# A change to a kernel

A Trainium2 kernel in Tile. Each change is traced through the code before it is run; then its result is given, and at the end why.

## The inputs

From the reference program:

~~~python
D_MODEL = 1024
BATCH = 1
SEQ = 1024
DEPTH = 1
CHUNK = 64
CONV_CH = D_MODEL // 2
CONV_WIDTH = 31
RET_HEADS = 8
RET_DV = (D_MODEL // 2) // RET_HEADS
RET_DK = RET_DV // 2
D_MIX = CONV_CH + RET_HEADS * RET_DV
N_MEM = 256
XATTN_HEADS = 4
XATTN_HEAD_DIM = D_MODEL // XATTN_HEADS
D_FF = 4 * D_MODEL
ROPE_BASE = 10000.0
EPS = 1e-6
IN_SPLITS = (CONV_CH, CONV_CH, RET_HEADS * RET_DK, RET_HEADS * RET_DK, RET_HEADS * RET_DV, RET_HEADS * RET_DV)
D_IN = sum(IN_SPLITS)
GRID_W = 64
CTX_LEN = 256
N_HEADS = 8
N_KV_HEADS = 2
HEAD_DIM = 64
GQA_GROUP = N_HEADS // N_KV_HEADS
ATT_WIDTH = N_HEADS * HEAD_DIM
KV_WIDTH = N_KV_HEADS * HEAD_DIM
CONV_WIDTH_2 = D_MODEL - ATT_WIDTH
CONV_GROUPS = 8
CONV_K = 3
WINDOW = 128
BLOCK = 128
ROPE_THETA = 10000.0
N_EXPERTS = 16
EC_CAPACITY_FACTOR = 2
D_EXPERT = 1024
IN_WIDTH = ATT_WIDTH + 2 * KV_WIDTH + 3 * CONV_WIDTH_2
_drawn_inputs = setup_inputs
def setup_inputs(seed=0):
    out = dict(first_inputs(seed))
    for name, value in second_inputs(seed + 1).items():
        if name != "x":
            out[name + "_2"] = value
    return out
def setup_inputs(seed=0):
    import zlib
    import numpy as np
    out = dict(_drawn_inputs(seed))
    spreads = {}
    factors = {'norm_mix_w': 2.868,
     'conv_b': 3.204,
     'conv_ln_w': 5.297,
     'conv_ln_b': 6.616,
     'ret_gn_w': 6.232,
     'norm_xattn_w': 8.0,
     'norm_mem_w': 8.0,
     'norm_mlp_w': 3.073,
     'ctx_2': 3.867,
     'b_ada_2': 4.615,
     'sink_2': 8.0,
     'g_ffn_2': 3.066}
    for name, (base, spread) in spreads.items():
        noise = np.random.default_rng([zlib.crc32(name.encode()), seed]).standard_normal(out[name].shape)
        drawn = base * np.exp(spread * noise) if base else spread * noise
        out[name] = __import__('jax').numpy.asarray(drawn.astype(out[name].dtype))
    for name, factor in factors.items():
        out[name] = (out[name] * factor).astype(out[name].dtype)
    return out
~~~

## The kernel

This version passes the check below. Parts that the changes do not touch are left out, as marked.

~~~python
import math
from contextlib import ExitStack
import numpy as np
import concourse.bass as bass
import concourse.tile as tile
from concourse import mybir
from concourse._compat import with_exitstack
F32 = mybir.dt.float32
F32R = mybir.dt.float32r
BF = mybir.dt.bfloat16
I32 = mybir.dt.int32
U32 = mybir.dt.uint32
AF = mybir.ActivationFunctionType
OP = mybir.AluOpType
AX = mybir.AxisListType
EPS = 1e-6
MLP_CHUNKS = [2, 2] + [4] * 7
D = 1024
S = 1024
HALF = 512
NEG = -1.0e30
INV_FREQ = [1.0, 0.5623413324356079, 0.3162277638912201, 0.17782793939113617,
# ... lines 23 to 27 left out
def tile_kernel(ctx: ExitStack, tc: tile.TileContext, d, out, stop=None, dbg=None):
    nc = tc.nc
    pe, act, dve, pool = nc.tensor, nc.scalar, nc.vector, nc.gpsimd
    cst = ctx.enter_context(tc.tile_pool(name="cst", bufs=1))
    sb = ctx.enter_context(tc.tile_pool(name="sb", bufs=1))
    psum = ExitStack()
    ps = [psum.enter_context(tc.tile_pool(name="psA", bufs=1, space=bass.MemoryType.PSUM))]
    def new_psum(name):
        psum.close()
        ps[0] = psum.enter_context(tc.tile_pool(name=name, bufs=1, space=bass.MemoryType.PSUM))
    ctx.callback(psum.close)
    dr = ctx.enter_context(tc.tile_pool(name="dr", bufs=1, space=bass.MemoryType.DRAM))
    cnt = [0]
    def nm(s):
        cnt[0] += 1
        return f"{s}_{cnt[0]}"
    def R(i, shape, dt=F32, name="r"):
        return sb.tile(shape, dt, tag=f"R{i}", bufs=1, name=nm(name))
    def T(i, shape, dt=F32, name="t"):
        return sb.tile(shape, dt, tag=f"T{i}", bufs=1, name=nm(name))
    def B(i, name="b"):
        return ps[0].tile([128, 512], F32, tag=f"B{i}", bufs=1, name=nm(name))
    class Ring:
        def __init__(self, items):
            self.items, self.n = list(items), 0
        def __call__(self):
            self.n += 1
            return self.items[(self.n - 1) % len(self.items)]
    tn = {}
    def tiny(shape, role=None, ring=32):
        n = tn.get(role, 0)
        tn[role] = n + 1
        return sb.tile(shape, F32, tag=f"y{role or ''}{n % ring}", bufs=1, name=nm("y"))
    ident = cst.tile([128, 128], F32, name="ident")
    with tc.high_priority(offset=4500):
        nc.sync.dma_start(ident, d["ident"])
    small = cst.tile([128, 216], F32, name="small")
    with tc.high_priority(offset=4000):
        nc.sync.dma_start(small, d["small"])
    kc = cst.tile([128, 40], F32, name="kc")
# ... lines 68 to 79 left out
    def bcast(t, src, n):
        nc.sync.dma_start(t, bass.AP(tensor=src.tensor, offset=src.offset, ap=[[0, 128], [1, n]]))
        return t
    def bc(i, src, n=1024):
        return bcast(R(i, [128, n], name="bc"), src, n)
    def split(hi, lo, src):
        act.activation(hi, src, AF.Copy)
        dve.tensor_sub(lo, src, hi.bitcast(F32))
    raw_ring = [Ring([("raw", i) for i in range(3)])]
    w_ring = [Ring(range(5))]
    def raw_unit(src):
        pre, i = raw_ring[0]()
        raw = sb.tile([128, 1024], F32, tag=f"{pre}{i}", bufs=1, name=nm("raw"))
        nc.sync.dma_start(raw, src)
        return raw
    def wunits(src, i0, n, ahead=1500):
        res = []
        with tc.high_priority(offset=ahead):
            for u in range(i0, i0 + n):
                raw = raw_unit(src[u])
                w = sb.tile([128, 2, 1024], F32R, tag=f"W{w_ring[0]()}", bufs=1, name=nm("w"))
                split(w[:, 0, :], w[:, 1, :], raw)
                res.append(w)
        return res
    def mm3(out_, l, r, first, last):
        pe.matmul(out_, l[0], r[0], start=first, stop=False)
        pe.matmul(out_, l[0], r[1], start=False, stop=False)
        pe.matmul(out_, l[1], r[0], start=False, stop=last)
    def tm_part(p, lhs, units, k0, first, last):
        n = 2 * len(units)
        for k in range(n):
            w = units[k // 2]
            o = (k % 2) * 512
            mm3(p, lhs(k0 + k), (w[:, 0, o:o + 512], w[:, 1, o:o + 512]), first and k == 0, last and k == n - 1)
    def tm_block(p, lhs, units):
        tm_part(p, lhs, units, 0, True, True)
    def fm_block(p, unit, rhs, n=512):
        for k in range(8):
            mm3(p[:, :n], (unit[:, 0, k * 128:(k + 1) * 128], unit[:, 1, k * 128:(k + 1) * 128]),
                rhs(k), k == 0, k == 7)
    def rsqrt_of(ss, scale, n=1, eps=EPS):
        v = tiny([128, n])
        dve.tensor_scalar(v, ss, scale, eps, op0=OP.mult, op1=OP.add)
        s = tiny([128, n])
        act.activation(s, v, AF.Sqrt)
        r = tiny([128, n])
        dve.reciprocal(r, s)
        a = tiny([128, n])
        dve.tensor_mul(a, r, r)
        dve.tensor_mul(a, a, v)
        dve.tensor_scalar(a, a, -0.5, 1.5, op0=OP.mult, op1=OP.add)
        r2 = tiny([128, n])
        dve.tensor_mul(r2, r, a)
        return r2
    junk = cst.tile([128, 1024], BF, name="junk")
    def sumsq(x):
        ss = tiny([128, 1])
        act.activation(junk, x, AF.Square, accum_out=ss)
        return ss
    def row_rstd(x):
        return rsqrt_of(sumsq(x), 1.0 / D)
    def unit_rows(x):
        dve.tensor_scalar(x, x, row_rstd(x), None, op0=OP.mult)
        return x
    def scaled(dst, x, r, gain):
        dve.scalar_tensor_tensor(dst, x, r, gain, op0=OP.mult, op1=OP.mult)
        return dst
    tmod = Ring([4, 5, 7])
    def evac_split(hi, lo, p, gain=None, shift=None):
        if gain is None:
            act.activation(hi, p, AF.Copy)
            dve.tensor_sub(lo, p, hi.bitcast(F32))
        elif shift is None:
            act.activation(hi, p, AF.Copy, scale=gain)
            dve.scalar_tensor_tensor(lo, p, gain, hi.bitcast(F32), op0=OP.mult, op1=OP.subtract)
        else:
            n = p.shape[-1]
            f = T(tmod(), [128, n], name="mod")
            act.activation(f, p, AF.Identity, scale=gain, bias=shift)
            dve.tensor_copy(hi, f)
            dve.tensor_sub(lo, f, hi.bitcast(F32))
    def col(c, k):
        return None if c is None else c[:, k:k + 1]
    def to_fm(xs, regs, banks, name="hT", gain=None, shift=None):
        res = []
        for k, reg in enumerate(regs):
            p = B(banks(), "ptT")
            for j, x in enumerate(xs):
                pe.transpose(p[:, j * 128:(j + 1) * 128], x[:, k * 128:(k + 1) * 128], ident)
            h = R(reg, [128, 2, 512], F32R, name=name)
            evac_split(h[:, 0, :], h[:, 1, :], p, col(gain, k), col(shift, k))
            res.append(h)
        return res
    def fm_pairs(xs, regs, banks, gain, shift=None):
        res = []
        for kp in range(4):
            p = B(banks(), "ptP")
            for kk in range(2):
                for j, x in enumerate(xs):
                    o = kk * 256 + j * 128
                    k = 2 * kp + kk
                    pe.transpose(p[:, o:o + 128], x[:, k * 128:(k + 1) * 128], ident)
            h = R(regs[kp], [128, 2, 2, 256], F32R, name="hP")
            p3 = p.rearrange("p (k n) -> p k n", k=2)
            for kk in range(2):
                k = 2 * kp + kk
                evac_split(h[:, kk, 0, :], h[:, kk, 1, :], p3[:, kk, :], col(gain, k), col(shift, k))
            res.append(h)
        return res
    def pair_rhs(hP, sl):
        def f(k):
            h = hP[k // 2]
            return (h[:, k % 2, 0, sl], h[:, k % 2, 1, sl])
        return f
    def fm_one(x, regs, banks, parts=(0, 1), res=None, gain=None, shift=None):
        res = {} if res is None else res
        for kp in parts:
            p = B(banks(), "pt1")
            for kk in range(4):
                k = 4 * kp + kk
                pe.transpose(p[:, kk * 128:(kk + 1) * 128], x[:, k * 128:(k + 1) * 128], ident)
            h = R(regs[kp], [128, 2, 512], F32R, name="x1T")
            if gain is None:
                evac_split(h[:, 0, :], h[:, 1, :], p)
            else:
                f = T(tmod(), [128, 512], name="mod")
                for kk in range(4):
                    k, cs_ = 4 * kp + kk, rows(kk)
                    act.activation(f[:, cs_], p[:, cs_], AF.Identity, scale=col(gain, k), bias=col(shift, k))
                dve.tensor_copy(h[:, 0, :], f)
                dve.tensor_sub(h[:, 1, :], f, h[:, 0, :].bitcast(F32))
            res[kp] = h
        def f(k):
            h = res[k // 4]
            o = (k % 4) * 128
            return (h[:, 0, o:o + 128], h[:, 1, o:o + 128])
        return f, res
    def tile_of(hT, t):
        half, j = divmod(t, 4)
        def f(k):
            h = hT[half][k]
            return (h[:, 0, j * 128:(j + 1) * 128], h[:, 1, j * 128:(j + 1) * 128])
        return f
    def half_of(hT, half):
        def f(k):
            h = hT[half][k]
            return (h[:, 0, :], h[:, 1, :])
        return f
    def rows(t, n=1):
        return slice(t * 128, (t + n) * 128)
    def dbg_store(name, ap, src):
        if dbg is not None and name in dbg:
            nc.gpsimd.dma_start(dbg[name][ap], src)
    def load(t, src):
        nc.sync.dma_start(t, src)
        return t
    def store(dst, t):
        nc.sync.dma_start(dst, t)
    def dram(shape, name, dt=F32):
        return dr.tile(shape, dt, name=name)
    H = {0: list(range(0, 8)), 1: list(range(8, 16))}
# ... lines 241 to 244 left out
    for half in range(2):
        with tc.high_priority(offset=4000 if half == 0 else 0):
            xs = [load(R([17, 18, 19, 20, 24, 25, 26, 27][half * 4 + j], [128, 1024], name="x"), x_d[rows(half * 4 + j), :])
                  for j in range(4)]
            hT[half] = to_fm([unit_rows(x) for x in xs], H[half], pt, gain=g_in)
    xs = [unit_rows(load(R(28 + j, [128, 1024], name="mem"), d["mem"][rows(j), :])) for j in range(2)]
    memT = fm_pairs(xs, [16, 22, 23, 32], pt, g_mem)
    pos_i = cst.tile([128, 8], I32, name="pos_i")
    load(pos_i, d["positions"])
    posf = cst.tile([128, 8], F32, name="posf")
# ... lines 255 to 259 left out
    TWO_PI = 2 * math.pi
# ... lines 261 to 263 left out
    MAGIC = 12582912.0
    def turns(k, a, unit):
        dve.tensor_scalar(k, a, 1.0 / (TWO_PI * unit), MAGIC, op0=OP.mult, op1=OP.add)
        dve.tensor_scalar(k, k, MAGIC, unit, op0=OP.subtract, op1=OP.mult)
    def less(a, k, c):
        dve.scalar_tensor_tensor(a, k, -c, a, op0=OP.mult, op1=OP.add)
# ... lines 270 to 290 left out
    for c in range(4):
        ua, ub = wunits(d["w_in_fm"], 2 * c, 2)
        for half in range(2):
            sl = slice(half * HALF, (half + 1) * HALF)
            p = B(pm(), "cb")
            fm_block(p, ub, half_of(hT, half))
# ... lines 297 to 301 left out
            dve.tensor_mul(uh, p, sg)
            store(u_d[c][:, sl], uh)
    with tc.high_priority(offset=-3000):
        for c in range(4):
# ... lines 306 to 308 left out
            for s in range(1, 31):
                dve.scalar_tensor_tensor(yc[:, s:], uc[:, :1024 - s], convw[:, c, 30 - s:31 - s], yc[:, s:],
                                         op0=OP.mult, op1=OP.add)
            store(y_d[c], yc)
    qr_d = [dram([128, 2, 512], f"qr_{t}") for t in range(8)]
    v_d = [dram([128, 512], f"v_{t}") for t in range(8)]
    yr_d = [dram([128, 512], f"yr_{t}") for t in range(8)]
    uni = wunits(d["w_in_tm"], 4, 4)
    for t in range(8):
        p = B(pm(), "qk")
# ... lines 319 to 322 left out
        A = T(4 + 2 * (t % 2), [128, 512], name="rotA")
# ... lines 324 to 328 left out
        A = A.rearrange("p (g h f) -> p g h f", g=16, h=2)
        Bt = Bt.rearrange("p (g h f) -> p g h f", g=16, h=2)
        dve.tensor_sub(dst[:, :, 0, :], A[:, :, 0, :], Bt[:, :, 1, :])
        dve.tensor_add(dst[:, :, 1, :], Bt[:, :, 0, :], A[:, :, 1, :])
        store(qr_d[t][:, 0, :], r2)
    uni = wunits(d["w_in_tm"], 8, 4)
    pv_ring = Ring([0, 1])
    uv = uni
    def v_tile(t):
        p = B(pv_ring(), "v")
        tm_block(p, tile_of(hT, t), uv)
        r2 = T(tr2(), [128, 512], name="vt")
        act.activation(r2, p, AF.Copy)
        store(v_d[t], r2)
    M = load(R(21, [128, 8, 128], name="M"), d["decay"].rearrange("p (h i) -> p h i", h=8))
    St = T(7, [128, 512], name="St")
# ... lines 345 to 347 left out
    def retention(t):
# ... lines 349 to 358 left out
        qkT = qkTs[0][:, t % 2, :]
        act.activation(qkT, p, AF.Copy)
        for hh in range(4):
            hs = slice(32 * hh, 32 * hh + 32)
            act.activation(qbd[hs, :, hh, :], p[hs, 0:256].rearrange("p (b i) -> p b i", b=2), AF.Copy)
        PT = []
        for b in range(2):
# ... lines 366 to 371 left out
        for b in range(2):
            p = B(3 + b, "yin")
            for q in range(2):
                ps_ = slice(q * 256, (q + 1) * 256)
                pe.matmul(p[:, ps_], vt[:, rows(2 * b + q)], PT[b][:, ps_], start=True, stop=True)
            pv = p.rearrange("p (q h i) -> p q h i", q=2, h=2)
            for r in range(2):
                act.activation(yF[64 * r:64 * r + 64, 2 * b:2 * b + 2, :], pv[64 * r:64 * r + 64, :, r, :], AF.Copy)
        p = B(2, "yT")
        for q in range(4):
# ... lines 382 to 384 left out
        if t > 0:
            px = B(5, "yx")
            for b in range(2):
                ss = slice(b * 256, (b + 1) * 256)
                pe.matmul(px[:, ss], qkT[:, rows(b)], St[:, ss], start=True, stop=True)
            yx = T(6, [128, 8, 64], name="yx")
            dve.tensor_mul(yx, px.rearrange("p (h e) -> p h e", h=8), xi[:, :, None].to_broadcast([128, 8, 64]))
# ... lines 392 to 394 left out
        if t < 7:
# ... lines 396 to 400 left out
            for b in range(2):
                vs = slice(b * 256, (b + 1) * 256)
                pe.matmul(p[:, vs], kzf[:, rows(b)], vt[:, vs], start=True, stop=True)
            p4 = p.rearrange("p (b h e) -> p b h e", b=2, h=4)
            for hh in range(4):
                hs = slice(32 * hh, 32 * hh + 32)
                act.activation(kvm[hs, :, hh, :], p4[hs, :, hh, :], AF.Copy)
            if t == 0:
                dve.tensor_copy(St, kvm.rearrange("p b h e -> p (b h e)"))
            else:
                for b in range(2):
                    vs = slice(b * 256, (b + 1) * 256)
                    dve.scalar_tensor_tensor(St[:, vs], St[:, vs], g128[:, b:b + 1], kvm[:, b].rearrange("p h e -> p (h e)"),
                                             op0=OP.mult, op1=OP.add)
        st = tiny([128, 8, 6], "bst", 1)
        with tc.high_priority(offset=200):
            mv = tiny([128, 8, 2], "bmv", 2)
            for h in range(8):
                dve.bn_stats(st[:, h, :], yt[:, h, :])
            for h in range(8):
                dve.bn_aggr(mv[:, h, :], st[:, h, :])
            r = rsqrt_of(mv[:, :, 1], 1.0, n=8)
            for h in range(8):
                dve.tensor_scalar(yt[:, h, :], yt[:, h, :], mv[:, h, 0:1], r[:, h:h + 1], op0=OP.subtract, op1=OP.mult)
            ytf = yt.rearrange("p h e -> p (h e)")
            dve.tensor_mul(ytf, rg, ytf)
        store(yr_d[t], ytf)
    for t in range(8):
        v_tile(t)
    ug = wunits(d["w_in_tm"], 0, 4)
    def rg_tile(t):
        p = B(pv_ring(), "rg")
        tm_block(p, tile_of(hT, t), ug)
        r2 = T(tr2(), [128, 512], name="rg")
        act.activation(r2, p, AF.Silu)
        store(qr_d[t][:, 1, :], r2)
    for t in range(4):
        rg_tile(t)
# ... lines 439 to 443 left out
    H = {0: [0, 1, 2, 3, 8, 9, 10, 11], 1: [4, 5, 6, 7, 12, 13, 14, 15]}
    ptl = Ring([6, 7])
    zr = Ring([0, 1, 2, 3])
    def merged_ret(half):
        yr = [R(17 + 2 * half + i, [128, 2, 512], name="yr") for i in range(2)]
        for j in range(4):
            load(yr[j // 2][:, j % 2, :], yr_d[half * 4 + j])
        return to_fm([yr[j // 2][:, j % 2, :] for j in range(4)], H[half][:4], ptl, name="mT", gain=g_ret)
    def merged_conv(half):
        hs = slice(half * HALF, (half + 1) * HALF)
        yh = [R(17 + i, [128, 2, 512], name="yh") for i in range(2)]
        for c in range(4):
            load(yh[c // 2][:, c % 2, :], y_d[c][:, hs])
        zs = []
        for j in range(4):
            p = B(ptl(), "yc")
            for c in range(4):
                pe.transpose(p[:, c * 128:(c + 1) * 128], yh[c // 2][:, c % 2, rows(j)], ident)
            st = tiny([128, 6])
            mv = tiny([128, 2])
            dve.bn_stats(st, p)
            dve.bn_aggr(mv, st)
            r = rsqrt_of(mv[:, 1:2], 1.0)
            z = R(zr(), [128, 512], name="z")
            dve.tensor_scalar(z, p, mv[:, 0:1], r, op0=OP.subtract, op1=OP.mult)
            zs.append(z)
        con = []
        for c in range(4):
# ... lines 472 to 474 left out
            f = R(19 + c % 2, [128, 512], name="zsl")
            act.activation(f, p, AF.Silu, scale=col(ln_w, c), bias=col(ln_b, c))
            m = R(H[half][4 + c], [128, 2, 512], F32R, name="mT")
            split(m[:, 0, :], m[:, 1, :], f)
            con.append(m)
        return con
# ... lines 481 to 484 left out
    for h in range(4):
        uni = wunits(d["xk_fm"], 2 * h, 2)
        p = B(pmem(), "km")
        for b in range(2):
            fm_block(p[:, b * 256:(b + 1) * 256], uni[b], pair_rhs(memT, slice(0, 256)), n=256)
        kt = R(24 + h, [128, 2, 512], F32R, name="Kt")
        evac_split(kt[:, 0, :], kt[:, 1, :], p)
        Kt.append(kt)
    for nb in range(2):
        uni = wunits(d["xv_tm"], 4 * nb, 4)
        for j in range(2):
            p = B(pmem(), "vm")
# ... lines 497 to 503 left out
    def add_out(src, units_src, act_T, tiles, dst_d, name, hxr):
        for nb in range(2):
            uni = wunits(units_src, 4 * nb, 4)
            cs = slice(nb * 512, (nb + 1) * 512)
            for t in tiles:
                x = load(hxr(), src[rows(t), cs])
                p = B(pm(), "wo")
                tm_block(p, tile_of(act_T, t), uni)
                dve.tensor_add(x, p, x)
                store(dst_d[rows(t), cs], x)
                dbg_store(name, (rows(t), cs), x)
    def hx_place():
        return T(hxT(), [128, 512], name="hx")
    def normed(src, half, g, regs, hregs, name):
        xs = []
        for j in range(4):
            x = load(R(regs[j], [128, 1024], name="hin"), src[rows(half * 4 + j), :])
            xs.append(unit_rows(x))
        return to_fm(xs, hregs, pt, name=name, gain=g)
    h1_d = dram([1024, 1024], "h1_d")
    h2_d = dram([1024, 1024], "h2_d")
    HIN = [17, 18, 19, 20]
# ... lines 526 to 530 left out
    def xattn(half):
        oT = []
        for h in range(4):
            uni = wunits(d["xq_fm"], 2 * h, 2)
            qT = []
            for b in range(2):
# ... lines 537 to 542 left out
            for jp in range(2):
                p = B(pt(), "sc")
                for jj in range(2):
                    js = rows(2 * jp + jj)
                    for b in range(2):
                        ks = slice(b * 256, (b + 1) * 256)
                        mm3(p[:, jj * 256:(jj + 1) * 256], (qT[b][:, 0, js], qT[b][:, 1, js]),
                            (Kt[h][:, 0, ks], Kt[h][:, 1, ks]), b == 0, b == 1)
                mx = tiny([128, 2])
                p3 = p.rearrange("p (j m) -> p j m", j=2)
                dve.tensor_reduce(mx, p3, axis=AX.X, op=OP.max)
                nmx = tiny([128, 2])
                dve.tensor_scalar(nmx, mx, -1.0 / 16, None, op0=OP.mult)
                P = T(Pring(), [128, 2, 256], name="P")
                sm = tiny([128, 2])
                for jj in range(2):
                    act.activation(P[:, jj, :], p3[:, jj, :], AF.Exp, bias=nmx[:, jj:jj + 1], scale=1.0 / 16,
                                   accum_out=sm[:, jj:jj + 1])
                rs = tiny([128, 2])
                dve.reciprocal(rs, sm)
                for jj in range(2):
                    dve.tensor_scalar(P[:, jj, :], P[:, jj, :], rs[:, jj:jj + 1], None, op0=OP.mult)
                    Ps.append(P[:, jj, :])
            PT = []
# ... lines 567 to 594 left out
    ones = cst.tile([128, 1], F32, name="ones")
    dve.memset(ones, 1.0)
    cs = cst.tile([128, 16], F32, name="cs")
    act.activation(cs, cvec, AF.Silu)
    def mod_group(g):
        r0, sl = g // 2, slice((g % 2) * 512, (g % 2) * 512 + 512)
        srcs = [(0, r0)] + ([(8, 6 + r0)] if r0 < 2 else [])
        accs = [T(4 + i, [128, 512], name="macc") for i in range(len(srcs))]
# ... lines 603 to 613 left out
        for (_, r), a in zip(srcs, accs):
# ... lines 615 to 617 left out
            dve.tensor_add(row, p[:1, :], ba)
            store(mod_d[r:r + 1, sl], row)
    rr = Ring([0, 1])
    rv = Ring([2, 3])
    UT = {0: [16, 21, 22, 23], 1: [17, 18, 19, 20]}
    ch0 = 0
    for ch, fbs in enumerate(MLP_CHUNKS):
        uT = {0: [], 1: []}
        for fb in range(fbs):
            uni = wunits(d["up_fm"], ch0 + fb, 1)
            for half in range(2):
                p = B(pm(), "up")
# ... lines 630 to 632 left out
                v = T(rv(), [128, 512], name="sq")
                act.activation(v, r, AF.Square)
                ut = R(UT[half][fb], [128, 2, 512], F32R, name="uT")
                dve.tensor_copy(ut[:, 0, :], v)
# ... lines 637 to 644 left out
        for nb, t in order:
            if nb not in uni:
                uni[nb] = wunits(d["down_tm"], ch0 + nb * nu, nu)
            sl = slice(nb * 512, (nb + 1) * 512)
            p = B(pm(), "dn")
            tm_block(p, tile_of(uT, t), uni[nb])
            dve.tensor_add(acc[t][:, sl], p, acc[t][:, sl])
        ch0 += fbs
        if 1 <= ch < 7:
            mod_group(2 * ch - 2)
            mod_group(2 * ch - 1)
    def row_bc(i, r):
        return bc(i, mod_d[r:r + 1, :])
    def gain_of(i, src, r, tmp):
        a = row_bc(i, r)
        g = bc(tmp, src)
        dve.scalar_tensor_tensor(a, a, 1.0, g, op0=OP.add, op1=OP.mult)
        return a
    wf = bc(32, d["norm_f_w"])
    modc = cst.tile([128, 4, 8], F32, name="modc")
# ... lines 665 to 671 left out
    Z = [4, 5, 6, 7, 16, 17, 18, 19]
    zs = []
    for t in range(8):
        x = acc[t]
        dbg_store("h3", (rows(t), slice(0, 1024)), x)
        s1 = sumsq(x)
        dve.tensor_mul(x, x, wf)
        s2 = sumsq(x)
        r = rsqrt_of(s1, 1.0 / D)
        q2 = tiny([128, 1])
        dve.tensor_mul(q2, r, r)
        dve.tensor_mul(q2, q2, s2)
        r2 = rsqrt_of(q2, 1.0 / D)
        r3 = tiny([128, 1])
        dve.tensor_mul(r3, r, r2)
        z = R(Z[t], [128, 1024], name="z")
        dve.tensor_scalar(z, x, r3, None, op0=OP.mult)
        act.activation(x, x, AF.Copy, scale=r)
        store(x2_d[rows(t), :], x)
        zs.append(z)
    cx = [unit_rows(load(R(12 + j, [128, 1024], name="ctx"), d["ctx"][rows(j), :])) for j in range(2)]
    hT2[0] = to_fm(zs[:4], H[0], pt, name="hT2", gain=a1, shift=sh1)
    rope = load(T(8, [128, 2, 8, 32], name="rope"), d["rope"].rearrange("p (c t f) -> p c t f", c=2, t=8))
    def rotate(dst, p, nh, t):
        pv = p.rearrange("p (g f) -> p g f", f=32)
        A = T(2, [128, nh * 64], name="rA")
# ... lines 698 to 702 left out
        A = A.rearrange("p (h x f) -> p h x f", h=nh, x=2)
# ... lines 704 to 708 left out
    def kv_tile(lhs, uni, t, kdst, vdst):
# ... lines 710 to 719 left out
        else:
            act.activation(kr, p[:, 0:128], AF.Copy)
        kd = wk.rearrange("p (h l i e) -> p h l i e", h=2, l=2, i=2)
        kr3 = kr.rearrange("p (h e) -> p h e", h=2)
        for i in range(2):
            act.activation(kd[:, :, 0, i, :], kr3, AF.Copy)
            dve.tensor_sub(kd[:, :, 1, i, :], kr3, kd[:, :, 0, 0, :].bitcast(F32))
        pp = B(pt(), "kT")
        for i in range(4):
            pe.transpose(pp[:, rows(i)], wk[:, rows(i)].bitcast(F32), ident)
        for i in range(4):
            act.activation(kdst[i], pp[:, rows(i)], AF.Copy)
        v2 = vdst.rearrange("p (h l e) -> p h l e", h=2, l=2)
        pv = p[:, 128:256].rearrange("p (h e) -> p h e", h=2)
# ... lines 734 to 739 left out
    def kv_latent(t, uni):
        kv_tile(tile_of(hT2, t), uni, t, [K2[i][:, rows(t)] for i in range(4)], V2[1 + t // 4][:, t % 4, :])
    def q_tile(t, uni):
        p = B(pm(), "q2")
        tm_block(p, tile_of(hT2, t), uni)
        qr = T(t % 2, [128, 512], name="qr")
        rotate(qr, p, 8, t)
        store(q_d[t], qr)
    ukv = wunits(d["w_in2_kv"], 0, 2)
    for t in range(4):
        kv_latent(t, ukv)
# ... lines 751 to 753 left out
    hT2[1] = to_fm(zs[4:], H[1], pt, name="hT2", gain=a1, shift=sh1)
    uq = wunits(d["w_in2_q"], 0, 4)
    for t in range(8):
        q_tile(t, uq)
    ukv = wunits(d["w_in2_kv"], 0, 2)
    for t in range(4, 8):
        kv_latent(t, ukv)
    sink8 = cst.tile([128, 8], F32, name="sink8")
    bcast(sink8, d["sink"], 8)
    nsink = cst.tile([128, 8], F32, name="nsink")
    dve.tensor_scalar(nsink, sink8, -1.0, None, op0=OP.mult)
    wmr = T(7, [128, 512], F32R, name="wmr")
    wm = load(T(8, [128, 512], name="wm"), d["wmask"])
    act.activation(wmr, wm, AF.Copy)
    identr = wmr[:, 384:512]
    at_d = [dram([512, 512], f"at_{h}") for h in range(2)]
    new_psum("psB")
    PO = Ring([5])
    PTB = Ring([6, 7])
    pT = Ring([(0, 1), (2, 3)])
    w_ring[0] = Ring(range(4))
    PW = sb.tile([128, 3, 640], F32, tag="W4", bufs=1, name="PW")
    def p_place(kv, i):
        if kv == 0:
            return R(28 + i, [128, 640], name="P2")
        return R(18, [128, 640], name="P2") if i == 3 else PW[:, i, :]
    def attention(t):
# ... lines 781 to 786 left out
        for r in range(2):
            src = p4[64 * r:64 * r + 64, :, :]
            act.activation(qT[0:64, :, r, :], src, AF.Copy)
            dve.tensor_sub(qT[64:128, :, r, :], src, qT[0:64, :, r, :].bitcast(F32))
        qT = qT.rearrange("p h r i -> p (h r) i")
# ... lines 792 to 794 left out
        for kv in range(2):
            Pl = []
            for hp in range(2):
                sm = tiny([128, 4, 2])
                nmx = tiny([128, 2])
                h0 = 4 * kv + 2 * hp
                for jj in range(2):
                    h = h0 + jj
                    s2 = ps[0].tile([128, 1024], F32, tag=f"D{jj}", bufs=1, name=nm("s2"))
# ... lines 804 to 808 left out
                    for l in range(2):
                        pe.matmul(pc, qT[:, h, :], K2c[:, 2 * kv + l, :], start=(l == 0), stop=(l == 1))
                    mx = tiny([128, 1])
                    with tc.high_priority(offset=1000):
                        dve.tensor_reduce(mx, sc, axis=AX.X, op=OP.max)
                        dve.scalar_tensor_tensor(nmx[:, jj:jj + 1], mx, -0.125, nsink[:, h:h + 1], op0=OP.mult, op1=OP.min)
                    P = p_place(kv, 2 * hp + jj)
                    act.activation(P[:, :256 + nl], sc, AF.Exp, bias=nmx[:, jj:jj + 1], scale=0.125,
                                   accum_out=sm[:, 0, jj:jj + 1])
                    Pl.append(P)
                dve.tensor_add(sm[:, 2, :], sink8[:, h0:h0 + 2], nmx)
                act.activation(sm[:, 1, :], sm[:, 2, :], AF.Exp)
                rs = tiny([128, 2])
                dve.tensor_add(rs, sm[:, 0, :], sm[:, 1, :])
                dve.reciprocal(rs, rs)
                for jj in range(2):
                    P = Pl[2 * hp + jj]
# ... lines 826 to 843 left out
            cor = T(4, [128, 512], name="cor")
            act.activation(cor[64:128, :], po[64:128, :], AF.Copy)
            att = T(5, [128, 512], name="att")
            dve.tensor_add(att[0:64, :], po[0:64, :], cor[64:128, :])
            ao = at_d[t // 4][kv * 256:(kv + 1) * 256, rows(t % 4)].rearrange("(h e) i -> e h i", h=4)
            store(ao, att[0:64, :].rearrange("p (h i) -> p h i", h=4))
    for t in range(8):
        attention(t)
    c_d = {}
    pmc = Ring([0])
    for c in range(4):
        uni = wunits(d["w_in2_fm"], 3 * c, 3)
        uc = R(16, [128, 1024], name="u2")
        yc = R(17, [128, 1024], name="y2")
        for half in range(2):
            sl = slice(half * HALF, (half + 1) * HALF)
            g = T(8, [128, 512], name="cg")
            p = B(pmc(), "cg")
            fm_block(p, uni[0], half_of(hT2, half))
            with tc.high_priority(offset=2000):
                act.activation(g, p, AF.Copy)
            p = B(pmc(), "hv")
            fm_block(p, uni[1], half_of(hT2, half))
            with tc.high_priority(offset=2000):
                dve.tensor_mul(uc[:, sl], p, g)
        with tc.high_priority(offset=2000):
            dve.tensor_scalar(yc, uc, convw2[:, c, 1:2], None, op0=OP.mult)
# ... lines 871 to 873 left out
        for half in range(2):
            sl = slice(half * HALF, (half + 1) * HALF)
            p = B(pmc(), "bg")
            fm_block(p, uni[2], half_of(hT2, half))
            with tc.high_priority(offset=2000):
                dve.tensor_mul(yc[:, sl], p, yc[:, sl])
            store(c_d[c][:, sl], yc[:, sl])
    w_ring[0] = Ring(range(5))
    new_psum("psC")
    gt1 = row_bc(16, 2)
# ... lines 884 to 891 left out
    modc2 = cst.tile([128, 2, 8], F32, name="modc2")
# ... lines 893 to 898 left out
    lbias = cst.tile([128, 16], F32, name="lbias")
    act.activation(lbias, p[:, :16], AF.Copy)
    dve.tensor_mul(wr, wr, modc2[:, 0, :, None].to_broadcast([128, 8, 16]))
    pw = Ring([0, 1, 2, 3])
# ... lines 903 to 906 left out
    def mixed(half):
        m2 = []
        for kp in range(4):
            f = R(mfr(), [128, 2, 512], name="mf")
            for i in range(2):
                k = 2 * kp + i
                load(f[:, i, :], at_d[half][rows(k), :] if k < 4 else c_d[k - 4][:, half * 512:(half + 1) * 512])
            for i in range(2):
                m = R(H[half][2 * kp + i], [128, 2, 512], F32R, name="m2")
                split(m[:, 0, :], m[:, 1, :], f[:, i, :])
                m2.append(m)
        m2 = {half: m2}
        hx = [load(R(24 + 4 * half + j, [128, 1024], name="x2"), x2_d[rows(half * 4 + j), :]) for j in range(4)]
        af = aff[:, :, 32 * half:32 * half + 16]
        for nb in range(2):
            uni = wunits(d["w_out2_tm"], 4 * nb, 4)
            for j in range(4):
                t = half * 4 + j
                x = hx[j]
                p = B(pw(), "wo2")
                tm_block(p, tile_of(m2, t), uni)
                sl = slice(nb * 512, (nb + 1) * 512)
                g = T(gtr(), [128, 512], name="gated")
                dve.tensor_mul(g, p, gt1[:, sl])
                dve.tensor_add(x[:, sl], g, x[:, sl])
                if nb == 0:
                    continue
                fT = R(fTr(), [128, 8, 128], name="x3T")
                for b in range(2):
                    p = B(pr_(), "x3T")
                    for i in range(4):
                        pe.transpose(p[:, rows(i)], x[:, rows(4 * b + i)], ident)
                    act.activation(fT[:, 4 * b:4 * b + 4, :].rearrange("p k i -> p (k i)"), p, AF.Copy)
                pl = B(pr_(), "lg")
                for k in range(8):
                    pe.matmul(pl[:, :16], fT[:, k, :], wr[:, k, :], start=(k == 0), stop=(k == 7))
                r = row_rstd(x)
                dve.scalar_tensor_tensor(af[:, j, :], pl[:, :16], r, lbias, op0=OP.mult, op1=OP.add)
                store(x3_d[rows(t), :], x)
                dbg_store("x3", (rows(t), slice(0, 1024)), x)
                scaled(x, x, r, a2)
                dve.tensor_add(x, x, sh2)
                store(hf_d[rows(t), :], x)
        mx = tiny([128, 4])
        dve.tensor_reduce(mx, af, axis=AX.X, op=OP.max)
        dve.tensor_sub(af, af, mx[:, :, None].to_broadcast([128, 4, 16]))
        act.activation(af, af, AF.Exp)
        sm = tiny([128, 4])
        dve.tensor_reduce(sm, af, axis=AX.X, op=OP.add)
        dve.reciprocal(sm, sm)
        dve.tensor_mul(af, af, sm[:, :, None].to_broadcast([128, 4, 16]))
    mixed(0)
    mixed(1)
# ... lines 960 to 963 left out
    for j in range(4):
        pe.transpose(p[:48, rows(j)], aff[:, j, :], ident)
    act.activation(aT, p[:48, :], AF.Copy)
    top = T(5, [48, 3, 128], name="top")
    G, Iu, If = top[:, 0, :], top[:, 1, :].bitcast(U32), top[:, 2, :]
    for r in range(16):
        sl = slice(8 * r, 8 * r + 8)
        dve.max(G[:, sl], aT)
        dve.max_index(Iu[:, sl], G[:, sl], aT)
        if r < 15:
            dve.match_replace(out=aT, in_to_replace=G[:, sl], in_values=aT, imm_value=-1.0)
    dve.tensor_scalar(If, Iu, kc[:48, 38:39], None, op0=OP.add)
    p = B(4, "GT")
    pe.transpose(p[:, 0:48], G, ident[:48, :48])
    pe.transpose(p[:, 48:96], If, ident[:48, :48])
    gi = T(0, [128, 2, 3, 16], name="gi")
    dve.tensor_copy(gi.rearrange("p a h e -> p (a h e)"), p[:, :96])
    A = gi[:, :, 0, :]
    p = B(5, "rev")
    pe.matmul(p[:, :96], anti, gi.rearrange("p a h e -> p (a h e)"), start=True, stop=True)
    bd = T(1, [128, 2, 3, 16], name="bd")
    dve.tensor_copy(bd.rearrange("p a h e -> p (a h e)"), p[:, :96])
    bv = bd[:, :, 2, :]
    GT = cst.tile([128, 16], F32, name="GT")
    IT = cst.tile([128, 16], U32, name="IT")
    pick = T(2, [128, 2, 16], name="pick")
    dve.tensor_sub(pick[:, 1, :], A[:, 1, :], bv[:, 1, :])
    dve.tensor_tensor(pick[:, 0, :], A[:, 0, :], bv[:, 0, :], op=OP.is_ge)
    dve.tensor_mul(pick[:, 1, :], pick[:, 1, :], pick[:, 0, :])
    dve.tensor_add(IT, pick[:, 1, :], bv[:, 1, :])
    dve.tensor_max(GT, A[:, 0, :], bv[:, 0, :])
    it_last = cst.tile([128, 1], F32, name="it_last")
    dve.tensor_add(it_last, pick[:, 1, 15:16], bv[:, 1, 15:16])
    raw_ring[0] = Ring([("R", i) for i in H[0] + [24, 25, 26, 27, 18, 19, 20, 21]]
                       + [("raw", i) for i in range(3)] + [("R", i) for i in H[1] + [32]])
    PTB = Ring([6, 7])
    gt2 = row_bc(16, 5)
    pga = Ring([0, 1, 2, 3])
    sar = Ring([0, 1])
    xT = {}
    def gather(e):
        xs = R(28, [128, 1024], name="xs")
        nc.gpsimd.indirect_dma_start(out=xs, out_offset=None, in_=hf_d,
                                     in_offset=bass.IndirectOffsetOnAxis(ap=IT[:, e:e + 1], axis=0))
        xT[e] = fm_one(xs, [29, 30], PTB)[0]
    gather(0)
    for e in range(16):
        hh = R(31, [128, 1024], name="hh")
        hreg = [22, 23]
        hT_, hres = None, {}
        for nb in range(2):
            sl = slice(nb * 512, (nb + 1) * 512)
            ua = wunits(d["experts"], e * 24 + nb * 8, 4, 1500 if e + nb else 1)
            p = B(pga(), "ga")
            tm_block(p, xT[e], ua)
            sa = T(sar(), [128, 512], name="sa")
            act.activation(sa, p, AF.Silu)
            uu = wunits(d["experts"], e * 24 + nb * 8 + 4, 4)
            p = B(pga(), "up")
            tm_block(p, xT[e], uu)
            dve.tensor_mul(hh[:, sl], p, sa)
            hT_, hres = fm_one(hh, hreg, PTB, parts=(nb,), res=hres)
        if e < 15:
            gather(e + 1)
        yy = R(17, [128, 1024], name="yy")
        pd = [B(4 + nb, "dn") for nb in range(2)]
        for kp in range(2):
            for nb in range(2):
                ud = wunits(d["experts"], e * 24 + 16 + kp * 4 + nb * 2, 2)
                tm_part(pd[nb], hT_, ud, 4 * kp, kp == 0, kp == 1)
        for nb in range(2):
            sl = slice(nb * 512, (nb + 1) * 512)
            dve.scalar_tensor_tensor(yy[:, sl], pd[nb], GT[:, e:e + 1], gt2[:, sl], op0=OP.mult, op1=OP.mult)
        if e < 15:
            nc.gpsimd.indirect_dma_start(out=x3_d, out_offset=bass.IndirectOffsetOnAxis(ap=IT[:, e:e + 1], axis=0),
                                         in_=yy, in_offset=None, compute_op=OP.add)
    gf = bc(28, d["g_final"])
    iota = bc(29, d["iota"])
    hot = R(31, [128, 1024], F32R, name="hot")
    dve.tensor_scalar(hot, iota, it_last, None, op0=OP.is_equal)
    yr = sb.tile([128, 2, 1024], F32R, tag=f"W{w_ring[0]()}", bufs=1, name=nm("yr"))
    for nb in range(2):
        sl = slice(nb * 512, (nb + 1) * 512)
        split(yr[:, 0, sl], yr[:, 1, sl], yy[:, sl])
    pf_ = Ring([6, 7, 0, 1, 2, 3])
    xs = [raw_unit(x3_d[rows(t), :]) for t in range(8)]
    for t in range(8):
        x = xs[t]
        for nb in range(2):
            sl = slice(nb * 512, (nb + 1) * 512)
            p = B(pf_(), "fin")
            for l in range(2):
                pe.matmul(p, hot[:, rows(t)], yr[:, l, sl], start=(l == 0), stop=(l == 1))
            dve.tensor_add(x[:, sl], p, x[:, sl])
        scaled(x, x, row_rstd(x), gf)
        store(out[rows(t), :], x)
def _tm(W, cols):
    K = W.shape[0]
    res = []
    for c0 in cols:
        b = W[:, c0:c0 + 512].reshape(K // 256, 2, 128, 512)
        res.append(np.transpose(b, (0, 2, 1, 3)).reshape(K // 256, 128, 1024))
    return np.ascontiguousarray(np.concatenate(res, 0))
def _fm(W, cols):
    res = []
    for c0 in cols:
        b = W[:, c0:c0 + 128].reshape(-1, 8, 128, 128)
        res.append(np.transpose(b, (0, 2, 1, 3)).reshape(-1, 128, 1024))
    return np.ascontiguousarray(np.concatenate(res, 0))
def _colp(v):
    return np.ascontiguousarray(v.reshape(-1, 128).T)
def _constants():
    h = np.arange(8, dtype=np.float64)
    lg = np.log1p(-np.exp2(-5.0 - h))
    p = np.arange(128)
    kc = np.zeros((128, 40), np.float32)
    sc = 32.0 ** -0.5
    kc[:, 0:8] = np.exp(lg[None, :] * (127 - p)[:, None])
    kc[:, 8:16] = np.exp(lg[None, :] * (p + 1)[:, None]) * sc
    for b in range(2):
        kc[:, 16 + b] = np.exp(lg[4 * b + p // 32] * 128)
    for hh in range(4):
        kc[:, 18 + hh] = (p // 32 == hh)
    kc[:, 38] = 512.0 * (p >= 32)
    kc[:, 22:38] = np.array(INV_FREQ, np.float32)[None, :]
    j = p[:, None]
    i = p[None, :]
    same = (j // 64) == (i // 64)
    M = np.zeros((128, 8, 128), np.float64)
    for hh in range(8):
        M[:, hh, :] = np.where(same, np.exp(lg[hh] * np.abs(i - j)), np.where(j < i, np.exp(lg[hh] * np.maximum(i - j, 0)), 0.0)) * sc
    row = np.repeat(np.arange(16), 64).astype(np.float32)
    col = np.tile(np.arange(64), 16).astype(np.float32)
    inv = np.array(INV_FREQ, np.float32)
    ang = np.concatenate([row[:, None] * inv, col[:, None] * inv], -1).astype(np.float64)
    rope = np.stack([np.cos(ang), np.sin(ang)], 0).reshape(2, 8, 128, 32)
    rope = np.ascontiguousarray(np.transpose(rope, (2, 0, 1, 3)).reshape(128, 512).astype(np.float32))
    wm = np.zeros((128, 512), np.float32)
    wm[:, 0:128] = np.where(j < i, NEG, 0.0).T
    wm[:, 256:384] = np.where(j > i, NEG, 0.0).T
    wm[:, 384:512] = np.eye(128)
    return {"ident": np.eye(128, dtype=np.float32), "iota": np.arange(1024, dtype=np.float32), "anti": np.ascontiguousarray(np.eye(128, dtype=np.float32)[::-1]), "kconst": kc, "rope": rope, "wmask": wm,
            "decay": M.reshape(128, 1024).astype(np.float32)}
def layout(inputs):
    f = {k: np.asarray(v) for k, v in inputs.items()}
    a = dict(_constants())
    a["x"] = f["x"][0]
    a["positions"] = np.ascontiguousarray(f["positions"].reshape(8, 128).T)
    small = np.zeros((128, 216), np.float32)
    small[:, 0:124] = np.transpose(f["conv_w"].reshape(31, 4, 128), (2, 1, 0)).reshape(128, 124)
    small[:, 124:128] = _colp(f["conv_b"])
    small[:, 128:140] = np.transpose(f["conv_w_2"].reshape(3, 4, 128), (2, 1, 0)).reshape(128, 12)
    small[:, 140:148] = _colp(f["c_2"][0])
    small[:, 148:156] = _colp(f["c_ctx_2"])
    for i, n in enumerate(("norm_mix_w", "norm_xattn_w", "norm_mlp_w", "norm_mem_w")):
        small[:, 156 + 8 * i:164 + 8 * i] = _colp(f[n])
# ... lines 1120 to 1131 left out
    W = f["w_in"]
# ... lines 1133 to 1148 left out
    W = f["w_in_2"][0]
# ... lines 1150 to 1157 left out
    for e in range(16):
        for nb in (0, 512):
            ex += [_tm(wg[e], [nb]), _tm(wu[e], [nb])]
        for kp in (0, 512):
            ex += [_tm(wd[e][kp:kp + 512], [0, 512])]
    a["experts"] = np.concatenate(ex, 0)
    return a
def build(shapes, stop=None, dbg=None):
    import concourse.bacc as bacc
    nc = bacc.Bacc("TRN2", target_bir_lowering=False, num_devices=1)
    d = {n: nc.dram_tensor(n, s, dt, kind="ExternalInput").ap() for n, (s, dt) in shapes.items()}
    out = nc.dram_tensor("out_0_dram", (S, D), F32, kind="ExternalOutput").ap()
    dd = {n: nc.dram_tensor(n, s, F32, kind="ExternalOutput").ap() for n, s in (dbg or {}).items()}
    with tile.TileContext(nc) as tc:
        tile_kernel(tc, d, out, stop=stop, dbg=dd)
    return nc
def kernel(**inputs):
    from concourse.bass_utils import run_bass_kernel_spmd as _run
    arrays = layout(inputs)
    nc = build({n: (v.shape, mybir.dt.from_np(v.dtype)) for n, v in arrays.items()})
    r = _run(nc, [arrays], core_ids=[0])
    return r.results[0]["out_0_dram"].reshape(1, S, D)
~~~

## The check

Each version is built for the chip and then run in the instruction-level simulator with its race detector on. The run must end, and the outputs must be finite and agree with the reference within bounds. A version can fail by a data race, a semaphore race, a deadlock, NaN or inf, wrong values, a read of memory that it has not written, or a refusal by the build. The simulator fills memory that was never written with NaN and refuses most reads of bytes that still belong to an earlier tile. Tile gives a tile its slot at its first write; tiles of one tag take their slots in the order in which the code first writes them, while other ready work may be reordered; a deadlock over slots is found when the kernel is built.

## Change 1, to the kernel above

~~~diff
--- before.py
+++ after.py
@@ -1027,36 +1027,67 @@
             gather(e + 1)
         yy = R(17, [128, 1024], name="yy")
         pd = [B(4 + nb, "dn") for nb in range(2)]
-        for kp in range(2):
-            for nb in range(2):
-                ud = wunits(d["experts"], e * 24 + 16 + kp * 4 + nb * 2, 2)
-                tm_part(pd[nb], hT_, ud, 4 * kp, kp == 0, kp == 1)
-        for nb in range(2):
+        def down(kp, nb):
+            ud = wunits(d["experts"], e * 24 + 16 + kp * 4 + nb * 2, 2)
+            tm_part(pd[nb], hT_, ud, 4 * kp, kp == 0, kp == 1)
+        def gated_rows(nb):
             sl = slice(nb * 512, (nb + 1) * 512)
             dve.scalar_tensor_tensor(yy[:, sl], pd[nb], GT[:, e:e + 1], gt2[:, sl], op0=OP.mult, op1=OP.mult)
         if e < 15:
+            for kp in range(2):
+                for nb in range(2):
+                    down(kp, nb)
+            for nb in range(2):
+                gated_rows(nb)
             nc.gpsimd.indirect_dma_start(out=x3_d, out_offset=bass.IndirectOffsetOnAxis(ap=IT[:, e:e + 1], axis=0),
                                          in_=yy, in_offset=None, compute_op=OP.add)
     gf = bc(28, d["g_final"])
     iota = bc(29, d["iota"])
     hot = R(31, [128, 1024], F32R, name="hot")
     dve.tensor_scalar(hot, iota, it_last, None, op0=OP.is_equal)
-    yr = sb.tile([128, 2, 1024], F32R, tag=f"W{w_ring[0]()}", bufs=1, name=nm("yr"))
-    for nb in range(2):
-        sl = slice(nb * 512, (nb + 1) * 512)
-        split(yr[:, 0, sl], yr[:, 1, sl], yy[:, sl])
+    warm = tiny([128, 1])
+    act.activation(warm, sa[:, 0:1], AF.Square)
+    act.activation(warm, warm, AF.Sqrt)
+    yr = [R(29 + nb, [128, 2, 512], F32R, name="yr") for nb in range(2)]
     pf_ = Ring([6, 7, 0, 1, 2, 3])
+    ss = cst.tile([128, 2, 8], F32, name="ss")
+    xs = []
+    lo_, hi_ = slice(0, 512), slice(512, 1024)
+    def last_rows(nb):
+        gated_rows(nb)
+        sl = (lo_, hi_)[nb]
+        split(yr[nb][:, 0, :], yr[nb][:, 1, :], yy[:, sl])
+    def add_last(nb, t):
+        x, sl = xs[t], (lo_, hi_)[nb]
+        p = B(pf_(), "fin")
+        for l in range(2):
+            pe.matmul(p, hot[:, rows(t)], yr[nb][:, l, :], start=(l == 0), stop=(l == 1))
+        dve.tensor_add(x[:, sl], p, x[:, sl])
+        act.activation(junk[:, sl], x[:, sl], AF.Square, accum_out=ss[:, nb, t:t + 1])
+        if nb == 0:
+            pool.tensor_mul(x[:, sl], x[:, sl], gf[:, sl])
+    down(0, 0)
+    down(1, 0)
+    last_rows(0)
+    down(0, 1)
     xs = [raw_unit(x3_d[rows(t), :]) for t in range(8)]
-    for t in range(8):
-        x = xs[t]
-        for nb in range(2):
-            sl = slice(nb * 512, (nb + 1) * 512)
-            p = B(pf_(), "fin")
-            for l in range(2):
-                pe.matmul(p, hot[:, rows(t)], yr[:, l, sl], start=(l == 0), stop=(l == 1))
-            dve.tensor_add(x[:, sl], p, x[:, sl])
-        scaled(x, x, row_rstd(x), gf)
-        store(out[rows(t), :], x)
+    for t in range(6):
+        add_last(0, t)
+    down(1, 1)
+    for t in range(6, 8):
+        add_last(0, t)
+    last_rows(1)
+    for t4 in (0, 4):
+        for t in range(t4, t4 + 4):
+            add_last(1, t)
+        sm = tiny([128, 4])
+        dve.tensor_add(sm, ss[:, 0, t4:t4 + 4], ss[:, 1, t4:t4 + 4])
+        r = rsqrt_of(sm, 1.0 / D, 4)
+        for t in range(t4, t4 + 4):
+            x, rt = xs[t], r[:, t - t4:t - t4 + 1]
+            act.activation(x[:, lo_], x[:, lo_], AF.Copy, scale=rt)
+            scaled(x[:, hi_], x[:, hi_], rt, gf[:, hi_])
+            store(out[rows(t), :], x)
 def _tm(W, cols):
     K = W.shape[0]
     res = []
~~~

### Trace

1. Hunk by hunk, in order.
 - Expert loop tail: the inline down loops become `down(kp, nb)` and `gated_rows(nb)`. They touch banks B4/B5 (`pd`), `yy` (R17), the W ring and the raw ring. They run inside the loop only for `e < 15`, before the scatter to `x3_d`.
 - `gf` (R28), `iota` (R29) and `hot` (R31) are unchanged, but now precede the last expert's down products.
 - `warm`: one `tiny` [128,1], which reads `sa` (T0/T1).
 - `yr`: one [128,2,1024] W slot becomes two [128,2,512] tiles in R29 and R30.
 - `ss`: new `cst` tile [128,2,8]. `lo_`, `hi_`, `last_rows` and `add_last` are new, with banks 6,7,0,1,2,3, `junk` and a Pool multiply.
 - Final sequence: down(0,0), down(1,0), last_rows(0), down(0,1), eight `x3_d` loads, add_last(0,0..5), down(1,1), add_last(0,6..7), last_rows(1), then two groups of four tiles with a batched `rsqrt_of`.

2. Do the functions defined in the loop see the right values when called after it? `down` reads `e`, `hT_`, `pd`; `gated_rows` reads `yy`, `pd`, `GT`, `e`, `gt2`. After the loop `e` is 15, and no later line rebinds it. `pd`, `yy` and `hT_` are those of expert 15. Each `sl` is local to its function. `add_last` reads `xs`, rebound by `xs = [raw_unit(...)...]` before its first call. The new outer names `ss` and `sm` shadow nothing: `sumsq`, `retention`, `xattn`, `attention` and `mixed` assign their own on the printed lines, and `rsqrt_of` has `ss` as a parameter.

3. Weight indices for e=15: base 360+16=376. down(0,0) takes units 376,377; down(1,0) takes 380,381; down(0,1) takes 378,379; down(1,1) takes 382,383. The layout per expert is 16 gate/up units, then kp 0 as nb 0, nb 1, then kp 1: the printed `_tm(wd[e][kp:kp + 512], [0, 512])` yields two units per column block. The last index, 383, is the last of 16*24=384. `k0 = 4 * kp` reads `hT_` 0..3 from R22 and 4..7 from R23.

4. Accumulation: is a group broken by interleaving? `pd[0]` in B4 starts in down(0,0) and stops in down(1,0), with nothing between. `pd[1]` in B5 starts in down(0,1) and stops in down(1,1); between them six "fin" groups go to banks 6,7,0,1,2,3. The Trainium skill's PSUM page limits a first-matmul clear to its own 2 KiB bank, and none of those is B5. Each tile is a full bank, so B5 keeps its bits and partial sum. `gated_rows(0)` reads B4 while PE may write B5: different banks, so no collision.

5. Fin banks: 16 `B(pf_())` calls. Trip 0 takes B6, trip 5 takes B3, trip 6 (after down(1,1)) takes B6 again, trip 15 takes B3. Each has one reader, `dve.tensor_add(x[:, sl], p, x[:, sl])`, traced before the bank's next tile. Earlier holders were "pt1" in 6/7 and "ga"/"up" in 0..3, whose readers are traced in the expert body. No lifetime overlaps in trace order.

6. R tags: can a new tile wait on one that is still needed?
 - R29: `xT[15]` part 0 is last read by the "up" products, then `iota` is last read by `hot`, then `yr[0]` is first written in last_rows(0).
 - R30: `xT[15]` part 1, then `yr[1]`, first written in last_rows(1).
 - R31: `hh` of expert 15 is last read by the transposes in `fm_one`, then `hot`. The down products read R22/R23, not `hh`.
 - R28: gathered rows of expert 15, then `gf`.
 - R17: `yy` of expert 14 is read by its scatter, then `yy` of 15. The half written by gated_rows(0) is read by split before the other half exists, and that split reads only `yy[:, 0:512]`.
 Both `yr` tiles are 4096 bytes a partition, the size of the x1T tiles of those tags.

7. Raw ring: eight loads are now held while down(1,1) takes two more. The ring has 8+4+4+3+8+1=28 entries. From the first `xs` entry, entries 0..7 are held and down(1,1) takes 8 and 9, all distinct. The ring's R numbers are 0..15, 18..21, 24..27 and 32; none is 16, 17, 22, 23 or 28..31, which are held meanwhile. No slot cycle follows.

8. W ring: four down calls take eight of five cycled tags. down(1,1)'s tiles reuse tags whose previous units were read by earlier down products, traced before. `yr` no longer takes a W tag, so nothing in W outlives its products.

9. Does a queue cycle arise on SP or Pool? The `xs` loads need the expert 14 scatter into `x3_d`. That scatter needs only `yy` and `IT` of expert 14, never down(1,1) or the Pool multiply. The raw loads of down(1,1) carry priority 1500 and wait on nothing from `xs`. The DRAM tile `x3_d` has its accesses tracked, so read after scatter holds. The rows of expert 15 enter through `hot`, and the scatter stays excluded by `if e < 15`.

10. `warm`: `sa` is expert 15's nb=1 tile, fully written by Silu; column 0 exists. Square gives a non-negative value, so Sqrt is finite. No later T(0) or T(1) tile waits on it. Its `tiny` slot comes round only after 32 more; the remainder takes 2*(1+5)=12.

11. `ss`: who writes each element before the reads? add_last(0,t) writes `ss[:, 0, t]` for t 0..7. add_last(1,t) for t 0..3 writes `ss[:, 1, 0:4]` before the first `sm`, and t 4..7 before the second. The accumulator output is fp32 while `junk` is bf16, the elementwise output only. `sm` is [128,4], and `rsqrt_of(..., 4)` makes every `tiny` [128,4]. Column `t - t4` runs 0..3.

12. Arithmetic. Low half: square sum is taken on x after the addition and before `pool.tensor_mul`; the in-place multiply must follow ACT's read, a dependency that Tile tracks. The later ACT Copy with scale `rt` gives x*gf*r. High half: `scaled` gives x*r*gf. Both halves' squares enter `sm`, scaled by 1/1024. The result equals the old formula up to rounding.

13. Legality: the Pool multiply has all operands in SBUF, fp32, starting at partition 0, each core on its own partitions; the Trainium skill bars Pool from PSUM, and `p` is not an operand there. The multiply reads bytes that DVE wrote and ACT read, cross-engine dependencies on the same tile. The matmul takes F32R `hot` [128,128] and F32R `yr` [128,512], N=512, one bank. DVE inputs all start in quadrant 0.

14. Space: growth is one 64-byte `cst` tile plus padding; `tiny` tags already hold [128,8] and [128,4,2] shapes. A total cannot be formed.

15. Weighing: the left-out lines of `mixed` and the rest precede the change and carry no part of it. The riskiest new access is the eight held `xs` tiles with down(1,1) still to fetch. It closes on the 28-entry `raw_ring`. Next is `yr[0]` over `iota` in R29, closed by `dve.tensor_scalar(hot, iota, it_last, ...)` being traced first. No fault is found on any schedule, so the forecast is a pass.

Verdict before the run: it passes the check (chance of passing: 88 in 100).

### Result

The version passed the check. It also gave the right result on a Trainium2 chip.

## Why change 1 passed

A near version deadlocked:

~~~text
DeadlockException: Deadlock detected!
Tile w_3970_20955 (needed by I-20956, InstActivation from kernel.py::86) is waiting for a slot of tag 'W2' of pool 'sb' (bufs=1); all of that tag's slots are held by yr_3960_20904.
If the tiles on a line above must be live at the same time, raise bufs= for their tag or give some of them another tag.
  line 1208, in kernel: nc = build({n: (v.shape, mybir.dt.from_np(v.dtype)) for n, v in arrays.items()})
  line 1202, in build: with tile.TileContext(nc) as tc:
~~~

From that version to this one:

~~~diff
--- before.py
+++ after.py
@@ -1049,5 +1049,5 @@
     act.activation(warm, sa[:, 0:1], AF.Square)
     act.activation(warm, warm, AF.Sqrt)
-    yr = sb.tile([128, 2, 1024], F32R, tag=f"W{w_ring[0]()}", bufs=1, name=nm("yr"))
+    yr = [R(29 + nb, [128, 2, 512], F32R, name="yr") for nb in range(2)]
     pf_ = Ring([6, 7, 0, 1, 2, 3])
     ss = cst.tile([128, 2, 8], F32, name="ss")
@@ -1057,10 +1057,10 @@
         gated_rows(nb)
         sl = (lo_, hi_)[nb]
-        split(yr[:, 0, sl], yr[:, 1, sl], yy[:, sl])
+        split(yr[nb][:, 0, :], yr[nb][:, 1, :], yy[:, sl])
     def add_last(nb, t):
         x, sl = xs[t], (lo_, hi_)[nb]
         p = B(pf_(), "fin")
         for l in range(2):
-            pe.matmul(p, hot[:, rows(t)], yr[:, l, sl], start=(l == 0), stop=(l == 1))
+            pe.matmul(p, hot[:, rows(t)], yr[nb][:, l, :], start=(l == 0), stop=(l == 1))
         dve.tensor_add(x[:, sl], p, x[:, sl])
         act.activation(junk[:, sl], x[:, sl], AF.Square, accum_out=ss[:, nb, t:t + 1])
~~~

The place most likely to break is the slot of `yr`. Its first write is in `last_rows(0)`, and its last read is the matmul of `add_last(1, 7)`. Between them stand `down(0, 1)` and `down(1, 1)`, whose `wunits` calls need slots on the five-tag W ring.

The near version gave `yr` one W tag. Counting the tags drawn by the printed calls since the last `w_ring[0] = Ring(range(5))`, 16 in `mixed` and 15*24+16 for the experts make 392, so `yr` draws W2, if the left-out lines draw none. `down(0, 0)` takes W3 and W4, `down(1, 0)` takes W0 and W1, and `down(0, 1)` comes back to W2. Its `split` activation waits for `yr`; `yr` waits for `last_rows(1)`, which needs `pd[1]` from that same product. The message names exactly this: a `w` tile waiting on 'W2', held by `yr_3960_20904`.

`yr = [R(29 + nb, [128, 2, 512], F32R, name="yr") for nb in range(2)]` removes the edge. R29's `iota` is finished once `hot` is computed, R30 held only `xT[15]`, and `raw_ring` names neither. The deciding rule, a slot held from first write until last access, comes from the code's tags and the message. The kernel before the change used a W tag safely, because every `wunits` call preceded `yr`.

The trace in hindsight. The forecast was right. Step 8 decided it with "`yr` no longer takes a W tag", and step 6 closed the new homes R29 and R30; step 15 ranked the raw ring first instead.

Step 5 is false in "trip 15 takes B3": 15 mod 6 is 3, and entry 3 of `Ring([6, 7, 0, 1, 2, 3])` is B1. Step 9 is false in "needs only `yy` and `IT` of expert 14": that scatter accumulates into `x3_d`, so it also follows expert 13's scatter. Step 15 is false in "the left-out lines of `mixed`": `mixed` is printed whole, and the omissions lie before and after it. None of these closes a cycle.

The result settles the doubts over the raw ring, the open group in B5 and the Pool multiply for this version, on simulator and chip. Step 9 calls `x3_d` a DRAM tile, and the line that defines it is left out; the pass is consistent with that reading.

To carry over. When products are moved behind the first use of a tile that used to follow them all, count the ring tags drawn between that tile's first write and last read. If one repeats the tile's own tag, that tag has `bufs=1`, and the last read depends on that product, the slots deadlock.
